# Two-layer trunk: convolution, gated linear attention, biased attention and MLPs

A Trainium2 kernel in Tile, and a series of changes to it. Each change is traced through the code, then its result is given.

The kernel runs 256 tokens through two layers whose weights stream in as blocks of 1024 columns, one block per entry of `steps`. Each block is loaded eight steps ahead into a `raw` slot, split four steps ahead by ScalarE and VectorE into a high and a low F32R part, and multiplied on TensorE into PSUM banks taken from one tag of eight. When a group of steps ends, its `evac` function reads the bank out, and most of the remaining arithmetic is queued in `later`, which `flush` empties after the next sub-step's matmuls. Longer work (norm factors, gates, `gla_pair`, attention heads) consists of generators on `bg`; `advance()` raises `clock[0]` by one, runs at most one generator that is due, and is called four times per step, so until `end_gla` makes further calls, step s, index j reaches count 4s + j + 1. Tile dependencies are recorded in the order in which the code traces the instructions, and a read traced after a write waits for it.

## The inputs

The reference program's inputs, by name, type and shape:

~~~text
x: float32 [1, 256, 2048]
norm_mix_g: float32 [2, 2048]
norm_mlp_g: float32 [2, 2048]
final_norm_g: float32 [2048]
hyb_w_in: float32 [1, 2048, 6160]
conv_w: float32 [1, 3, 1024]
gla_w_gate2: float32 [1, 16, 512]
gla_b_gate: float32 [1, 512]
gla_norm_g: float32 [1, 256]
hyb_w_out: float32 [1, 2048, 2048]
attn_w_qkv: float32 [1, 2048, 6144]
attn_w_o: float32 [1, 2048, 2048]
mlp_w1: float32 [2, 2048, 8192]
mlp_w2: float32 [2, 8192, 2048]
~~~

## The kernel

This version passes the check below.

~~~python
import math
from collections import deque
from contextlib import ExitStack
import numpy as np
import concourse.bass as bass
import concourse.tile as tile
from concourse import mybir
from concourse._compat import with_exitstack
F32 = mybir.dt.float32
F32R = mybir.dt.float32r
U8 = mybir.dt.uint8
AF = mybir.ActivationFunctionType
OP = mybir.AluOpType
AX = mybir.AxisListType
P = 128
T = 256
D = 2048
NK = D // P
HEADS = 16
DH = 128
GH = 4
DK = 128
DV = 256
CONV = 1024
DFF = 8192
NCHUNK = 4
EPS = 1e-6
C_MIX0, C_MLP0, C_MIX1, C_MLP1, C_FIN = 0, 16, 32, 48, 64
C_CONV = 80
C_GLA = 104
N_VEC = 106
class Group:
    def __init__(self, src, first, n, kind, rhs, evac, korder=None):
        self.src, self.first, self.n, self.kind = src, first, n, kind
        self.rhs, self.evac, self.korder = rhs, evac, korder
        self.ps = {}
@with_exitstack
def trunk_kernel(ctx: ExitStack, tc, xin, vecs, w_in, w_gate, w_gate2, w_out, w_qkv, w_o, w1, w2, w2f,
                 cmat, dlmat, masks, out):
    nc = tc.nc
    pe, dve, act, pool = nc.tensor, nc.vector, nc.scalar, nc.gpsimd
    PSUM = bass.MemoryType.PSUM
    const = ctx.enter_context(tc.tile_pool(name="const", bufs=1))
    wts = ctx.enter_context(tc.tile_pool(name="wts", bufs=1))
    tmp = ctx.enter_context(tc.tile_pool(name="tmp", bufs=2))
    psum = ctx.enter_context(tc.tile_pool(name="psum", bufs=8, space=PSUM))
    ctx.enter_context(tc.manual_schedule())
    RAW, WB, LA = 4, 5, 4
    def bank(name):
        return psum.tile([P, 512], F32, tag="ps", name=name)
    vec = const.tile([P, N_VEC], F32, name="vec")
    cm = const.tile([P, 2, P], F32, name="cm")
    ident, cums = cm[:, 0, :], cm[:, 1, :]
    ones = const.tile([P, 1], F32, name="ones")
    x = const.tile([P, NK, T], F32, name="x")
    gpool = tc.alloc_tile_pool(name="gla", bufs=1)
    msk = gpool.tile([P, 8, P], U8, name="msk")
    wg2 = gpool.tile([P, 512], F32, name="wg2")
    ap_ = {}
    def end_gla():
        while bg:
            advance()
        gpool.release()
        ap_["p"] = ctx.enter_context(tc.tile_pool(name="att", bufs=2, reuse_waits="tile"))
        ap_["dl"] = ap_["p"].tile([P, 2, 384], F32, bufs=1, name="dl")
        act.dma_start(ap_["dl"], dlmat)
    act.dma_start(vec, vecs)
    dve.memset(ones, 1.0)
    act.activation(tmp.tile([P, 8], F32, tag="rv", name="first")[:, :1], ones, AF.Copy)
    steps = []
    def add(g):
        for i in range(g.n):
            steps.append((g, i))
    raws, his, los = {}, {}, {}
    def parts(s):
        return (slice(0, 512), slice(512, 1024)) if s == 0 else (slice(0, 1024),)
    def load(s):
        g, i = steps[s]
        raws[s] = wts.tile([P, 1024], F32, tag="raw", bufs=RAW, name=f"raw{s}")
        for c in parts(s):
            nc.sync.dma_start(raws[s][:, c], g.src[g.first + i, :, c])
    def split(s):
        r = raws.pop(s)
        h = his[s] = wts.tile([P, 1024], F32R, tag="wh", bufs=WB, name=f"wh{s}")
        lo = los[s] = wts.tile([P, 1024], F32R, tag="wl", bufs=WB, name=f"wl{s}")
        for c in parts(s):
            act.activation(h[:, c], r[:, c], AF.Copy)
            dve.tensor_tensor(lo[:, c], r[:, c], h[:, c].bitcast(F32), op=OP.subtract)
    def mm(out_, lhsT, rhs, start, stop):
        pe.matmul(out_, lhsT=lhsT, rhs=rhs, start=start, stop=stop, skip_group_check=True)
    def sub_a(g, i, j, wh, wl):
        if j not in g.ps:
            g.ps[j] = bank(f"acc{j}")
        p = g.ps[j]
        for kk in range(2):
            n = 2 * i + kk
            rhs = g.rhs(n)
            c = slice(kk * 512 + j * P, kk * 512 + (j + 1) * P)
            mm(p, wh[:, c], rhs, n == 0, False)
            mm(p[:, T:], wl[:, c], rhs[:, :T], False, n == 15)
    def sub_b(g, i, j, wh, wl):
        tt, kk = divmod(j, 2)
        if tt not in g.ps:
            g.ps[tt] = bank(f"accv{tt}")
        p = g.ps[tt]
        n = 2 * i + kk
        a = g.rhs(n)
        hi, lo = a[:, tt * P:(tt + 1) * P], a[:, T + tt * P:T + (tt + 1) * P]
        c = slice(kk * 512, (kk + 1) * 512)
        mm(p, hi, wh[:, c], n == 0, False)
        mm(p, lo, wh[:, c], False, False)
        mm(p, hi, wl[:, c], False, n == 15)
    def sub_g(g, i, j, wh, wl):
        if 0 not in g.ps:
            g.ps[0] = bank("accg")
        p = g.ps[0]
        for kk in range(2 * j, 2 * j + 2):
            n = 8 * i + kk
            rhs = g.rhs(n)
            c = slice(kk * P, (kk + 1) * P)
            mm(p, wh[:, c], rhs, n == 0, False)
            mm(p[:, T:], wl[:, c], rhs[:, :T], False, n == 15)
    bg = []
    clock = [0]
    def advance():
        clock[0] += 1
        for item in bg:
            if item[1] <= clock[0]:
                wait = next(item[0], None)
                if wait is None:
                    bg.remove(item)
                else:
                    item[1] = clock[0] + wait
                return
    def spawn(gen, after=1):
        bg.append([gen, clock[0] + after])
    xs = {}
    def scale_split(k, col):
        t = const.tile([P, 2 * T], F32R, tag=f"xs{k}", name=f"xs{k}")
        g_ = vec[:, col + k:col + k + 1]
        act.activation(t[:, :T], x[:, k, :], AF.Copy, scale=g_)
        dve.scalar_tensor_tensor(t[:, T:], x[:, k, :], g_, t[:, :T].bitcast(F32),
                                 op0=OP.mult, op1=OP.subtract)
        xs[k] = t
    ssq = {}
    def square_sum(k, first=0):
        if k == first:
            ssq["a"] = const.tile([P, T], F32, tag="ssq", bufs=2, name="ssq")
            act.activation(ssq["a"], x[:, k, :], AF.Square)
            ssq["all"] = [ssq["a"]]
        else:
            sq = tmp.tile([P, T], F32, tag="sq", name="sq")
            act.activation(sq, x[:, k, :], AF.Square)
            dve.tensor_tensor(ssq["a"], ssq["a"], sq, op=OP.add)
    def square_sum_pool(k):
        if k == 0:
            ssq["p"] = const.tile([P, T], F32, tag="ssq", bufs=2, name="ssqp")
            pool.tensor_tensor(ssq["p"], x[:, k, :], x[:, k, :], op=OP.mult)
        else:
            sq = tmp.tile([P, T], F32, tag="sqp", bufs=1, name="sqp")
            pool.tensor_tensor(sq, x[:, k, :], x[:, k, :], op=OP.mult)
            pool.tensor_tensor(ssq["p"], ssq["p"], sq, op=OP.add)
    R = {}
    def rsqrt_cols(dst, src, scale, n):
        v = tmp.tile([P, 8], F32, tag="rv", name="rv")[:, :n]
        a = tmp.tile([P, 8], F32, tag="ra", name="ra")[:, :n]
        dve.tensor_scalar(v, src, scale, EPS, op0=OP.mult, op1=OP.add)
        act.activation(a, v, AF.Sqrt)
        dve.reciprocal(dst, a)
        dve.tensor_tensor(a, dst, dst, op=OP.mult)
        dve.tensor_tensor(a, a, v, op=OP.mult)
        dve.tensor_scalar(a, a, -0.5, 1.5, op0=OP.mult, op1=OP.add)
        dve.tensor_tensor(dst, dst, a, op=OP.mult)
    def norm_factor():
        p = bank("pss")
        for tt in range(2):
            for a in ssq["all"]:
                mm(p[:, tt:tt + 1], a[:, tt * P:(tt + 1) * P], ones, a is ssq["all"][0],
                   a is ssq["all"][-1])
        yield 1
        c = R["c"] = const.tile([P, 2], F32, tag="rc", bufs=2, name="rc")
        rsqrt_cols(c, p[:, :2], 1.0 / D, 2)
        yield 7
        p = bank("prb")
        for tt in range(2):
            pe.matmul(p[:, tt * P:(tt + 1) * P], lhsT=c[:, tt:tt + 1].to_broadcast([P, P]),
                      rhs=ident, start=True, stop=True)
        yield 1
        b = R["b"] = const.tile([P, T], F32, tag="rb", bufs=2, name="rb")
        act.activation(b, p[:, :T], AF.Copy)
        yield 1
    def total(p, tag="u"):
        t = tmp.tile([P, T], F32, tag="t", bufs=3, name="t")
        act.activation(t, p[:, :T], AF.Copy)
        u = tmp.tile([P, T], F32, tag=tag, bufs=4, name=tag)
        dve.tensor_tensor(u, p[:, T:], t, op=OP.add)
        return u
    def split_into(t, v):
        act.activation(t[:, :T], v, AF.Copy)
        dve.tensor_tensor(t[:, T:], v, t[:, :T].bitcast(F32), op=OP.subtract)
    later = deque()
    def flush():
        while later:
            later.popleft()()
    def residual(k, p, col=None, last=False):
        dve.tensor_tensor(x[:, k, :], x[:, k, :], p[:, :T], op=OP.add)
        dve.tensor_tensor(x[:, k, :], x[:, k, :], p[:, T:], op=OP.add)
        if col is not None:
            def rest():
                if last:
                    if k == 0:
                        fp = ctx.enter_context(
                            tc.tile_pool(name="fin", bufs=1, reuse_waits="tile"))
                        xf["x"] = fp.tile([P, NK, T], F32, name="xf")
                    if k == NK - 1:
                        sq = tmp.tile([P, T], F32, tag="sq", name="sq")
                        act.activation(sq, x[:, k, :], AF.Square)
                        ssq["all"].append(sq)
                    else:
                        square_sum(k)
                    act.activation(xf["x"][:, k, :], x[:, k, :], AF.Copy,
                                   scale=vec[:, col + k:col + k + 1])
                else:
                    scale_split(k, col)
                    square_sum(k)
                if k == NK - 1 and not last:
                    spawn(norm_factor(), 15)
            later.append(rest)
    ys = {}
    def y_tile(k):
        ys[k] = const.tile([P, 2 * T], F32R, tag=f"ys{k}", name=f"ys{k}")
        return ys[k]
    gl = {"ended": 0}
    def evac_qk(pair):
        def f(j, p):
            if j == 0:
                gl["q", pair] = gpool.tile([P, 2, T], F32, tag="gq", bufs=2, name="gq")
                gl["k", pair] = gpool.tile([P, 2, T], F32, tag="gk", bufs=2, name="gk")
            u = total(p)
            def rest():
                if j < 2:
                    dve.scalar_tensor_tensor(gl["q", pair][:, j, :], u, DK ** -0.5, R["b"],
                                             op0=OP.mult, op1=OP.mult)
                else:
                    dve.tensor_tensor(gl["k", pair][:, j - 2, :], u, R["b"], op=OP.mult)
                    if j == 3:
                        gl["qk_done", pair] = True
            later.append(rest)
        return f
    def evac_v(store, i):
        def f(tt, p):
            if tt == 0:
                store[i] = (ap_["p"] if ap_ else gpool).tile([P, 2, 512], F32, tag="v", bufs=2, name="v")
            act.activation(store[i][:, tt, :], p, AF.Copy, scale=R["c"][:, tt:tt + 1])
        return f
    def evac_glow(j, p):
        t = total(p)
        ga = gl["ga"] = gpool.tile([32, T], F32, tag="ga", bufs=1, name="ga")
        dve.memset(ga, 1.0)
        dve.tensor_tensor(ga[:16, :], t[:16, :], R["b"][:16, :], op=OP.mult)
        spawn(gates(), 12)
    def gates():
        la = gl["la"] = gpool.tile([P, 2, 512], F32, tag="la", bufs=1, name="la")
        for tt in range(2):
            p = bank("pz")
            pe.matmul(p, lhsT=gl["ga"][:17, tt * P:(tt + 1) * P], rhs=wg2[:17, :],
                      start=True, stop=True)
            yield 2
            e = gpool.tile([P, 512], F32, tag="e", name="e")
            act.activation(e, p, AF.Abs)
            act.activation(e, e, AF.Exp, scale=-1.0)
            act.activation(e, e, AF.Ln, bias=1.0)
            dve.scalar_tensor_tensor(la[:, tt, :], p, 0.0, e, op0=OP.min, op1=OP.subtract)
            yield 1
    def gla_pair(pair):
        while gl["ended"] < pair:
            yield 1
        q, k = gl["q", pair], gl["k", pair]
        la = gl["la"]
        p = bank("pg")
        for h in range(2):
            for tt in range(2):
                c = (2 * pair + h) * P
                pe.matmul(p[:, h * T + tt * P:h * T + (tt + 1) * P], lhsT=la[:, tt, c:c + P],
                          rhs=cums, start=True, stop=True)
        yield 2
        G = gpool.tile([P, 2, T], F32, tag="G", name="G")
        act.activation(G.rearrange("p h t -> p (h t)"), p, AF.Copy)
        yield 2
        AT = gpool.tile([P, 4, P], F32, tag="AT", name="AT")
        dve.memset(AT, 0.0)
        off = gpool.tile([P, 2, P], F32, tag="off", name="off")
        E, W, PS = {}, {}, {}
        def halves(t, b):
            v = t.rearrange("p h (n s b) -> p (h n) s b", s=2, b=b)
            return v[:, :, 0, :], v[:, :, 1, :]
        def expo(lv):
            b = 1 << lv
            e = E[lv] = gpool.tile([P, 2, T], F32, tag="E", bufs=2, name="E")
            if b <= 64:
                g0, g1 = halves(G, b)
                e0, e1 = halves(e, b)
                mid = g0[:, :, b - 1:b].to_broadcast([P, T // b, b])
                dve.tensor_tensor(e0, mid, g0, op=OP.subtract)
                if b < 64:
                    dve.tensor_tensor(e1, g1, mid, op=OP.subtract)
                else:
                    dve.tensor_copy(e1, g1)
            else:
                for h in range(2):
                    g_, e_ = G[:, h, :], e[:, h, :]
                    dve.tensor_scalar(e_[:, 64:128], g_[:, 64:128], -1.0, g_[:, 127:128],
                                      op0=OP.mult, op1=OP.add)
                    dve.tensor_scalar(e_[:, 0:64], g_[:, 0:64], -1.0, g_[:, 63:64],
                                      op0=OP.mult, op1=OP.add)
                    dve.tensor_scalar(e_[:, 0:64], e_[:, 0:64], g_[:, 127:128], None, op0=OP.add)
                    dve.tensor_copy(e_[:, 128:192], g_[:, 128:192])
                    dve.tensor_scalar(e_[:, 192:256], g_[:, 192:256], g_[:, 191:192], None,
                                      op0=OP.add)
        def weigh(lv):
            b = 1 << lv
            w = W[lv] = gpool.tile([P, 2, T], F32, tag="W", bufs=2, name="W")
            e = E.pop(lv)
            for s, src in ((0, k), (1, q)):
                dve.tensor_tensor(halves(w, b)[s], halves(e, b)[s], halves(src, b)[s], op=OP.mult)
        def score(lv):
            p = PS[lv] = bank("psc")
            for h in range(2):
                if lv == 7:
                    w = W[lv]
                    pe.matmul(p[:, h * P:(h + 1) * P], lhsT=w[:, h, :P], rhs=w[:, h, P:],
                              start=True, stop=True)
                else:
                    for tt in range(2):
                        c = slice(tt * P, (tt + 1) * P)
                        l, r = (k, q) if lv < 0 else (W[lv], W[lv])
                        pe.matmul(p[:, (2 * h + tt) * P:(2 * h + tt + 1) * P], lhsT=l[:, h, c],
                                  rhs=r[:, h, c], start=True, stop=True)
        def merge(lv):
            p = PS.pop(lv)
            W.pop(lv, None)
            if lv == 7:
                act.activation(off.rearrange("p h t -> p (h t)"), p[:, :T], AF.Copy)
            else:
                m = msk[:, lv + 1, :].unsqueeze(1).to_broadcast([P, 4, P])
                dve.copy_predicated(AT, m, p.rearrange("p (b t) -> p b t", b=4))
        for st in range(9):
            if st < 8:
                expo(st)
                yield 2
                act.activation(E[st], E[st], AF.Exp)
            yield 2
            score(st - 1)
            yield 1
            if st < 8:
                weigh(st)
            yield 2
            merge(st - 1)
            yield 1
        yield 3
        v = gl["v"][pair]
        for h in range(2):
            po = bank("po")
            for dvt in range(2):
                c = slice(h * DV + dvt * P, h * DV + (dvt + 1) * P)
                o_ = po[:, dvt * T:(dvt + 1) * T]
                mm(o_[:, :P], v[:, 0, c], AT[:, 2 * h, :], True, True)
                mm(o_[:, P:], v[:, 0, c], off[:, h, :], True, False)
                mm(o_[:, P:], v[:, 1, c], AT[:, 2 * h + 1, :], False, True)
                yield 1
            sq = gpool.tile([P, 2, T], F32, tag="E", bufs=2, name="osq")
            act.activation(sq.rearrange("p d t -> p (d t)"), po, AF.Square)
            yield 4
            pss = bank("pos")
            for tt in range(2):
                for dvt in range(2):
                    mm(pss[:, tt:tt + 1], sq[:, dvt, tt * P:(tt + 1) * P], ones, dvt == 0,
                       dvt == 1)
            yield 1
            rc = tmp.tile([P, 2], F32, tag="orc", name="orc")
            rsqrt_cols(rc, pss[:, :2], 1.0 / DV, 2)
            yield 8
            prb = bank("porb")
            for tt in range(2):
                pe.matmul(prb[:, tt * P:(tt + 1) * P], lhsT=rc[:, tt:tt + 1].to_broadcast([P, P]),
                          rhs=ident, start=True, stop=True)
            yield 2
            rb = gpool.tile([P, T], F32, tag="orb", bufs=1, name="orb")
            act.activation(rb, prb[:, :T], AF.Copy)
            y = gpool.tile([P, 2, T], F32, tag="W", bufs=2, name="oy")
            for dvt in range(2):
                n = (2 * pair + h) * 2 + dvt
                dve.scalar_tensor_tensor(y[:, dvt, :], po[:, dvt * T:(dvt + 1) * T],
                                         vec[:, C_GLA + dvt:C_GLA + dvt + 1], rb,
                                         op0=OP.mult, op1=OP.mult)
                dve.tensor_tensor(y[:, dvt, :], y[:, dvt, :], gl["r"][:, n, :], op=OP.mult)
                split_into(y_tile(8 + n), y[:, dvt, :])
                yield 1
        gl["ended"] += 1
    def silu():
        r = gl["r"].rearrange("p n t -> p (n t)")
        act.activation(r, r, AF.Silu)
        yield 1
    def evac_r(half):
        def f(j, p):
            u = total(p)
            n = 4 * half + j
            def rest():
                if n == 0:
                    gl["r"] = gpool.tile([P, 8, T], F32, name="r")
                pool.tensor_tensor(gl["r"][:, n, :], u, R["b"], op=OP.mult)
                if n == 7:
                    spawn(silu(), 4)
            later.append(rest)
        return f
    cv = {}
    def evac_conv(which, half):
        def f(j, p):
            n = 4 * half + j
            if which == "c":
                t = tmp.tile([P, T], F32, tag="t", bufs=3, name="t")
                act.activation(t, p[:, :T], AF.Copy)
                u = cv[n] = gpool.tile([P, T], F32, tag=f"cc{j}", bufs=1, name=f"cc{j}")
                dve.tensor_tensor(u, p[:, T:], t, op=OP.add)
                return
            u = total(p)
            def rest_x():
                pool.tensor_tensor(u, u, cv[n], op=OP.mult)
                pool.tensor_tensor(u, u, R["b2"], op=OP.mult)
                y = cv[n]
                w = [vec[:, C_CONV + i * 8 + n:C_CONV + i * 8 + n + 1] for i in range(3)]
                yield 3
                act.activation(y, u, AF.Copy, scale=w[2])
                yield 2
                for s in (1, 2):
                    dve.scalar_tensor_tensor(y[:, s:], u[:, :T - s], w[2 - s], y[:, s:],
                                             op0=OP.mult, op1=OP.add)
            def rest_b():
                pool.tensor_tensor(u, u, R["b"], op=OP.mult)
                pool.tensor_tensor(u, u, cv[n], op=OP.mult)
                yield 4
                split_into(y_tile(n), u)
            spawn(rest_x() if which == "x" else rest_b())
        return f
    at = {}
    def evac_aqk(pair):
        def f(j, p):
            if j == 0:
                at["q", pair] = ap_["p"].tile([P, 2, T], F32, tag="gq", name="aq")
                at["k", pair] = ap_["p"].tile([P, 2, T], F32, tag="gk", name="ak")
            u = total(p)
            def rest():
                dst = at["q" if j < 2 else "k", pair][:, j % 2, :]
                dve.tensor_tensor(dst, u, R["b"], op=OP.mult)
                if j == 3:
                    (spawn(head(2 * pair), 4), spawn(head(2 * pair + 1), 5))
            later.append(rest)
        return f
    def head(h):
        q, k = at["q", h // 2][:, h % 2, :], at["k", h // 2][:, h % 2, :]
        v = at["v"][h // 4]
        vc = slice((h % 4) * DH, (h % 4 + 1) * DH)
        slope = 2.0 ** (-8.0 * (h + 1) / HEADS)
        bias = ap_["p"].tile([P, 384], F32, tag="bias", name="bias")
        dve.scalar_tensor_tensor(bias, ap_["dl"][:, 0, :], slope, ap_["dl"][:, 1, :], op0=OP.mult, op1=OP.add)
        ps = bank("pqk")
        pe.matmul(ps[:, :P], lhsT=q[:, :P], rhs=k[:, :P], start=True, stop=True)
        pe.matmul(ps[:, P:384], lhsT=q[:, P:], rhs=k, start=True, stop=True)
        yield 1
        st = ap_["p"].tile([P, 3, P], F32, tag="st", name="st")
        sf = st.rearrange("p b t -> p (b t)")
        dve.scalar_tensor_tensor(sf, ps[:, :384], DH ** -0.5, bias, op0=OP.mult, op1=OP.add)
        nm = ap_["p"].tile([P, 3], F32, tag="nm", name="nm")
        dve.tensor_reduce(nm, st, axis=AX.X, op=OP.max, negate=True)
        dve.tensor_tensor(nm[:, 1:2], nm[:, 1:2], nm[:, 2:3], op=OP.min)
        z = ap_["p"].tile([P, 2], F32, tag="z", name="z")
        act.activation(sf[:, :P], sf[:, :P], AF.Exp, bias=nm[:, 0:1], accum_out=z[:, 0:1])
        act.activation(sf[:, P:], sf[:, P:], AF.Exp, bias=nm[:, 1:2], accum_out=z[:, 1:2])
        yield 2
        dve.reciprocal(z, z)
        dve.tensor_scalar(sf[:, :P], sf[:, :P], z[:, 0:1], None, op0=OP.mult)
        dve.tensor_scalar(sf[:, P:], sf[:, P:], z[:, 1:2], None, op0=OP.mult)
        yield 9
        pt = bank("ppt")
        for b in range(3):
            pe.transpose(pt[:, b * P:(b + 1) * P], st[:, b, :], ident)
        yield 1
        pT = ap_["p"].tile([P, 384], F32, tag="pT", name="pT")
        act.activation(pT, pt[:, :384], AF.Copy)
        yield 3
        po = bank("pao")
        mm(po[:, :T], v[:, 0, vc], pT[:, :T], True, False)
        mm(po[:, P:T], v[:, 1, vc], pT[:, T:], False, True)
        yield 1
        y = y_tile(h)
        split_into(y, po[:, :T])
        yield 1
    hs = {}
    def evac_h(i):
        def f(j, p):
            u = total(p)
            n = 4 * i + j
            def rest():
                dve.tensor_tensor(u, u, R["b"], op=OP.mult)
                dve.scalar_tensor_tensor(u, u, 0.0, u, op0=OP.max, op1=OP.mult)
                hs[n] = const.tile([P, 2 * T], F32R, tag=f"ys{n}", name=f"hs{n}")
                split_into(hs[n], u)
            later.append(rest)
        return f
    xf = {}
    def add_mlp(layer, col, last=False):
        per = DFF // NCHUNK // 512
        for c in range(NCHUNK):
            for i in range(per):
                g = (layer * NCHUNK + c) * per + i
                add(Group(w1, g * 8, 8, "a", lambda n: xs[n], evac_h(i)))
            for i in range(4):
                g = (layer * NCHUNK + c) * 4 + i
                fin = c == NCHUNK - 1
                if last and fin and i == 3:
                    for j in range(4):
                        add(Group(w2f, 2 * j, 2, "g", lambda n: hs[n],
                                  lambda _, p, j=j: residual(12 + j, p, col, True)))
                    continue
                add(Group(w2, g * 8, 8, "a", lambda n: hs[n],
                          lambda j, p, i=i, fin=fin: residual(
                              4 * i + j, p, col if fin else None, last and fin)))
    YORDER = [0, 1, 2, 3, 8, 9, 10, 11, 12, 13, 14, 15, 4, 5, 6, 7]
    gl["v"], at["v"] = {}, {}
    X = lambda n: xs[n]
    triggers = {}
    for pair in range(2):
        add(Group(w_in, 32 * pair, 8, "a", X, evac_qk(pair)))
        if pair == 0:
            add(Group(w_gate, 0, 2, "g", X, evac_glow))
        add(Group(w_in, 32 * pair + 8, 8, "b", X, evac_v(gl["v"], pair)))
        triggers[len(steps)] = lambda pair=pair: spawn(gla_pair(pair), 6)
        if pair == 0:
            add(Group(w_in, 16, 8, "a", X, evac_r(0)))
            add(Group(w_in, 24, 8, "a", X, evac_r(1)))
    for half in range(2):
        for i, which in enumerate("cxb"):
            add(Group(w_in, 48 + 8 * (3 * half + i), 8, "a", X, evac_conv(which, half)))
    for i in range(4):
        add(Group(w_out, 8 * i, 8, "a", lambda n: ys[YORDER[n]],
                  lambda j, p, i=i: residual(4 * i + j, p, C_MLP0)))
    triggers[len(steps) + 8 * (DFF // 512 // NCHUNK)] = end_gla
    add_mlp(0, C_MIX1)
    for quad in range(4):
        add(Group(w_qkv, 24 * quad, 8, "b", X, evac_v(at["v"], quad)))
        for s in range(2):
            add(Group(w_qkv, 24 * quad + 8 + 8 * s, 8, "a", X, evac_aqk(2 * quad + s)))
    for i in range(4):
        add(Group(w_o, 8 * i, 8, "a", lambda n: ys[n],
                  lambda j, p, i=i: residual(4 * i + j, p, C_MLP1)))
    add_mlp(1, C_FIN, last=True)
    for i in range(8):
        nc.sync.dma_start(x[:, 2 * i:2 * i + 2, :], xin[:, 2 * i:2 * i + 2, :])
        if i < RAW:
            load(i)
    for s in range(LA):
        for k in (2 * s, 2 * s + 1):
            scale_split(k, C_MIX0)
            square_sum_pool(k)
        split(s)
        load(s + RAW)
    for k in range(2 * LA, NK):
        scale_split(k, C_MIX0)
    act.dma_start(cm, cmat)
    act.dma_start(wg2[:17, :], w_gate2)
    def first_norm():
        for k in range(8, NK):
            square_sum(k, 8)
            yield 1
        ssq["all"] = [ssq["a"], ssq["p"]]
        yield from norm_factor()
        b2 = R["b2"] = const.tile([P, T], F32, name="rb2")
        dve.tensor_tensor(b2, R["b"], R["b"], op=OP.mult)
        yield 1
    spawn(first_norm(), 8)
    def load_masks():
        for i in range(2):
            m = gpool.tile([P, 2, T], F32, tag="E", bufs=2, name="mload")
            mf = m.rearrange("p h t -> p (h t)")
            nc.sync.dma_start(mf, masks[:, 512 * i:512 * (i + 1)])
            pool.tensor_copy(msk[:, 4 * i:4 * i + 4, :].rearrange("p m t -> p (m t)"), mf)
            yield 8
    spawn(load_masks(), 40)
    SUB = {"a": (sub_a, 4), "b": (sub_b, 4), "g": (sub_g, 4)}
    for s, (g, i) in enumerate(steps):
        if s in triggers:
            flush()
            triggers[s]()
        if s + LA < len(steps):
            split(s + LA)
        if s + LA + RAW < len(steps):
            load(s + LA + RAW)
        f, n = SUB[g.kind]
        wh, wl = his.pop(s), los.pop(s)
        for j in range(n):
            f(g, i, j, wh, wl)
            flush()
            if i == g.n - 1:
                if g.kind == "a":
                    g.evac(j, g.ps.pop(j))
                elif g.kind == "b" and j % 2 == 1:
                    g.evac(j // 2, g.ps.pop(j // 2))
                elif g.kind == "g" and j == n - 1:
                    g.evac(0, g.ps.pop(0))
            advance()
    flush()
    while bg:
        advance()
    for _ in norm_factor():
        pass
    xf = xf["x"]
    for i in (6, 0, 1, 7, 2, 3, 4, 5):
        c = slice(2 * i, 2 * i + 2)
        eng = pool if i > 5 else dve
        eng.tensor_tensor(xf[:, c, :], xf[:, c, :],
                          R["b"].unsqueeze(1).to_broadcast([P, 2, T]), op=OP.mult)
    for i in (0, 1, 2, 6, 3, 4, 7, 5):
        c = slice(2 * i, 2 * i + 2)
        nc.sync.dma_start(out[:, c, :], xf[:, c, :])
def _blocks(w):
    n = w.shape[1] // 512
    return np.ascontiguousarray(
        w.reshape(8, 2, P, n, 512).transpose(3, 0, 2, 1, 4)).reshape(n * 8, P, 1024)
def _constants():
    i = np.arange(P)
    cm = np.zeros((P, 2, P), np.float32)
    cm[:, 0] = np.eye(P)
    cm[:, 1] = ((i[:, None] <= i[None, :]) & (i[:, None] // 64 == i[None, :] // 64)) / 16.0
    dl = np.zeros((P, 2, 3, P), np.float32)
    for b, (q0, k0) in enumerate(((0, 0), (P, 0), (P, P))):
        d = (q0 + i)[:, None] - (k0 + i)[None, :]
        n = (d >= 0) * ((d <= 128) * 1 + (d % 4 == 0) * 1 + (d % 16 == 0) * 1)
        dl[:, 0, b] = np.where(n > 0, -d, 0)
        dl[:, 1, b] = np.where(n > 0, np.log(np.maximum(n, 1)), -1e30)
    m = np.zeros((P, 8, P), np.float32)
    m[:, 0] = np.eye(P)
    for lv in range(7):
        b = 1 << lv
        same = i[:, None] // (2 * b) == i[None, :] // (2 * b)
        m[:, lv + 1] = same & ((i[:, None] // b) % 2 == 0) & ((i[None, :] // b) % 2 == 1)
    return cm, dl.reshape(P, 2, 384), m.reshape(P, 1024)
def _layout(x, norm_mix_g, norm_mlp_g, final_norm_g, hyb_w_in, conv_w, gla_w_gate2, gla_b_gate,
            gla_norm_g, hyb_w_out, attn_w_qkv, attn_w_o, mlp_w1, mlp_w2):
    f = lambda a: np.asarray(a)
    col = lambda v: f(v).reshape(-1, P).T
    a = {}
    a["xin"] = np.ascontiguousarray(f(x)[0].T.reshape(NK, P, T).transpose(1, 0, 2))
    a["vecs"] = np.ascontiguousarray(np.concatenate(
        [col(norm_mix_g[0]), col(norm_mlp_g[0]), col(norm_mix_g[1]), col(norm_mlp_g[1]),
         col(final_norm_g), col(conv_w[0][0]), col(conv_w[0][1]), col(conv_w[0][2]),
         col(gla_norm_g[0])], axis=1))
    w = f(hyb_w_in[0])
    ab, ac, ax, q, k, v, r, g = np.split(w, np.cumsum([1024] * 3 + [512] * 2 + [1024] * 2), axis=1)
    parts = []
    for pr in range(2):
        c = slice(pr * 256, pr * 256 + 256)
        parts += [q[:, c], k[:, c], v[:, pr * 512:pr * 512 + 512]] + [r] * (pr == 0)
    for h in range(2):
        c = slice(h * 512, h * 512 + 512)
        parts += [ac[:, c], ax[:, c], ab[:, c]]
    a["w_in"] = _blocks(np.concatenate(parts, axis=1))
    gp = np.zeros((2, P, 8, P), np.float32)
    gp[..., :16] = g.reshape(2, 8, P, 16).transpose(0, 2, 1, 3)
    a["w_gate"] = gp.reshape(2, P, 1024)
    a["w_gate2"] = np.concatenate([f(gla_w_gate2[0]), f(gla_b_gate[0])[None]], axis=0)
    wo = f(hyb_w_out[0]).reshape(NK, P, D)
    a["w_out"] = _blocks(wo[[0, 1, 2, 3, 8, 9, 10, 11, 12, 13, 14, 15, 4, 5, 6, 7]].reshape(D, D))
    w = f(attn_w_qkv[0])
    parts = []
    for quad in range(4):
        parts.append(w[:, 4096 + quad * 512:4096 + quad * 512 + 512])
        for s in range(2):
            c = quad * 512 + s * 256
            parts += [w[:, c:c + 256], w[:, 2048 + c:2048 + c + 256]]
    a["w_qkv"] = _blocks(np.concatenate(parts, axis=1))
    a["w_o"] = _blocks(f(attn_w_o[0]))
    a["w1"] = np.concatenate([_blocks(f(mlp_w1[l])) for l in range(2)])
    a["w2"] = np.concatenate([_blocks(f(mlp_w2[l]).reshape(NCHUNK, D, D)[c])
                              for l in range(2) for c in range(NCHUNK)])[:-8]
    a["w2f"] = np.ascontiguousarray(
        f(mlp_w2[1])[-D:, -512:].reshape(2, 8, P, 4, P).transpose(3, 0, 2, 1, 4)).reshape(8, P, 1024)
    a["cmat"], a["dlmat"], a["masks"] = _constants()
    return a
_ORDER = ["xin", "vecs", "w_in", "w_gate", "w_gate2", "w_out", "w_qkv", "w_o", "w1", "w2", "w2f",
          "cmat", "dlmat", "masks"]
def kernel(**inputs):
    import concourse.bacc as bacc
    from concourse.bass_utils import run_bass_kernel_spmd
    nc = bacc.Bacc("TRN2", target_bir_lowering=False, num_devices=1)
    arrays = {n: np.ascontiguousarray(v) for n, v in _layout(**inputs).items()}
    aps = {n: nc.dram_tensor(n, arrays[n].shape, mybir.dt.from_np(arrays[n].dtype),
                             kind="ExternalInput").ap() for n in _ORDER}
    out = nc.dram_tensor("out_dram", (P, NK, T), F32, kind="ExternalOutput").ap()
    with tile.TileContext(nc) as tc:
        trunk_kernel(tc, **aps, out=out)
    r = run_bass_kernel_spmd(nc, [arrays], core_ids=[0])
    o = r.results[0]["out_dram"]
    return np.ascontiguousarray(o.transpose(2, 1, 0)).reshape(1, T, D)
~~~

## The check

Each version is built for the chip and then run in the instruction-level simulator with its race detector on. The run must end, and the outputs must be finite and agree with the reference within bounds. A version can fail by a data race (a PSUM bank conflict among them), a semaphore race, a deadlock, NaN or inf, wrong values, a read of memory that it has not written, or a refusal by the build. The simulator fills memory that was never written with NaN and refuses most reads of bytes that still belong to an earlier tile. Tile gives a tile its slot at its first write; tiles of one tag take their slots in the order in which the code first writes them, while other ready work may be reordered; a deadlock over slots is found when the kernel is built.

## Change 1, to the kernel above

~~~diff
--- before.py
+++ after.py
@@ -388,29 +388,23 @@
             rb = gpool.tile([P, T], F32, tag="orb", bufs=1, name="orb")
             act.activation(rb, prb[:, :T], AF.Copy)
             y = gpool.tile([P, 2, T], F32, tag="W", bufs=2, name="oy")
+            dve.tensor_tensor(y, po.rearrange("p (d t) -> p d t", d=2),
+                              rb.unsqueeze(1).to_broadcast([P, 2, T]), op=OP.mult)
             for dvt in range(2):
                 n = (2 * pair + h) * 2 + dvt
-                dve.scalar_tensor_tensor(y[:, dvt, :], po[:, dvt * T:(dvt + 1) * T],
-                                         vec[:, C_GLA + dvt:C_GLA + dvt + 1], rb,
-                                         op0=OP.mult, op1=OP.mult)
-                dve.tensor_tensor(y[:, dvt, :], y[:, dvt, :], gl["r"][:, n, :], op=OP.mult)
+                dve.tensor_tensor(y[:, dvt, :], y[:, dvt, :], gl["r", n], op=OP.mult)
                 split_into(y_tile(8 + n), y[:, dvt, :])
                 yield 1
         gl["ended"] += 1
-    def silu():
-        r = gl["r"].rearrange("p n t -> p (n t)")
-        act.activation(r, r, AF.Silu)
-        yield 1
     def evac_r(half):
         def f(j, p):
             u = total(p)
             n = 4 * half + j
             def rest():
-                if n == 0:
-                    gl["r"] = gpool.tile([P, 8, T], F32, name="r")
-                pool.tensor_tensor(gl["r"][:, n, :], u, R["b"], op=OP.mult)
-                if n == 7:
-                    spawn(silu(), 4)
+                r = gl["r", n] = gpool.tile([P, T], F32, tag=f"r{n}", bufs=1, name=f"r{n}")
+                dve.tensor_tensor(u, u, R["b"], op=OP.mult)
+                act.activation(r, u, AF.Silu)
+                act.activation(r, r, AF.Copy, scale=vec[:, C_GLA + n % 2:C_GLA + n % 2 + 1])
             later.append(rest)
         return f
     cv = {}
~~~

The change replaces the single `gl["r"]` tile and its `silu()` with eight tiles `gl["r", n]`, activated and scaled by the `C_GLA` column in `evac_r`, and forms `y` from `po` and `rb` in one multiply. Two things are to be checked: whether each `gl["r", n]` is written before `gla_pair` reads it, and whether column `n % 2` is the gain that index `dvt` requires.

The two `evac_r` groups are steps 18–25 and 26–33. Their `rest` calls pass through `later`, and the last one, n = 7, is flushed at step 34, j = 0, before count 137. `gla_pair(0)` is spawned at count 72 with a delay of 6 and starts at 78. Its waits up to the multiply sum to 2 + 2 + 64 + 6 + 3 + 17 = 94, so `gl["r", n]` is first read at count 172 or later. Each of the eight tiles has its own tag and slot. All are written by then, and the multiply waits on the recorded ScalarE writes.

In `gla_pair`, `n = (2 * pair + h) * 2 + dvt`, and the first term is even, so n % 2 equals `dvt`. `evac_r` scales tile n by `vec[:, C_GLA + n % 2:C_GLA + n % 2 + 1]`, which is column `C_GLA + dvt`. The scale follows Silu in its own activation. `y` therefore collects `po`, `rb`, the gain and Silu of r, the same four factors as the removed lines.

Verdict: it passes the check.

Result: the version passed the check.

## Change 2, to the kernel above

~~~diff
--- before.py
+++ after.py
@@ -79,13 +79,15 @@
         raws[s] = wts.tile([P, 1024], F32, tag="raw", bufs=RAW, name=f"raw{s}")
         for c in parts(s):
             nc.sync.dma_start(raws[s][:, c], g.src[g.first + i, :, c])
-    def split(s):
+    def split_high(s):
+        his[s] = wts.tile([P, 1024], F32R, tag="wh", bufs=WB, name=f"wh{s}")
+        for c in parts(s):
+            act.activation(his[s][:, c], raws[s][:, c], AF.Copy)
+    def split_low(s):
         r = raws.pop(s)
-        h = his[s] = wts.tile([P, 1024], F32R, tag="wh", bufs=WB, name=f"wh{s}")
-        lo = los[s] = wts.tile([P, 1024], F32R, tag="wl", bufs=WB, name=f"wl{s}")
+        los[s] = wts.tile([P, 1024], F32R, tag="wl", bufs=WB, name=f"wl{s}")
         for c in parts(s):
-            act.activation(h[:, c], r[:, c], AF.Copy)
-            dve.tensor_tensor(lo[:, c], r[:, c], h[:, c].bitcast(F32), op=OP.subtract)
+            dve.tensor_tensor(los[s][:, c], r[:, c], his[s][:, c].bitcast(F32), op=OP.subtract)
     def mm(out_, lhsT, rhs, start, stop):
         pe.matmul(out_, lhsT=lhsT, rhs=rhs, start=start, stop=stop, skip_group_check=True)
     def sub_a(g, i, j, wh, wl):
@@ -245,8 +247,16 @@
                     dve.tensor_tensor(gl["k", pair][:, j - 2, :], u, R["b"], op=OP.mult)
                     if j == 3:
                         gl["qk_done", pair] = True
-            later.append(rest)
+            if pair == 0:
+                spawn(after_norm(rest))
+            else:
+                later.append(rest)
         return f
+    def after_norm(f):
+        while "b" not in R:
+            yield 1
+        f()
+        yield 1
     def evac_v(store, i):
         def f(tt, p):
             if tt == 0:
@@ -357,6 +367,9 @@
             yield 2
             merge(st - 1)
             yield 1
+        if pair == 0:
+            r = gl["r"].rearrange("p n t -> p (n t)")
+            act.activation(r, r, AF.Silu)
         yield 3
         v = gl["v"][pair]
         for h in range(2):
@@ -397,10 +410,6 @@
                 split_into(y_tile(8 + n), y[:, dvt, :])
                 yield 1
         gl["ended"] += 1
-    def silu():
-        r = gl["r"].rearrange("p n t -> p (n t)")
-        act.activation(r, r, AF.Silu)
-        yield 1
     def evac_r(half):
         def f(j, p):
             u = total(p)
@@ -409,8 +418,6 @@
                 if n == 0:
                     gl["r"] = gpool.tile([P, 8, T], F32, name="r")
                 pool.tensor_tensor(gl["r"][:, n, :], u, R["b"], op=OP.mult)
-                if n == 7:
-                    spawn(silu(), 4)
             later.append(rest)
         return f
     cv = {}
@@ -429,16 +436,16 @@
                 pool.tensor_tensor(u, u, R["b2"], op=OP.mult)
                 y = cv[n]
                 w = [vec[:, C_CONV + i * 8 + n:C_CONV + i * 8 + n + 1] for i in range(3)]
+                yield 3 + 2 * j
+                act.activation(y, u, AF.Copy, scale=w[2])
                 yield 3
-                act.activation(y, u, AF.Copy, scale=w[2])
-                yield 2
                 for s in (1, 2):
                     dve.scalar_tensor_tensor(y[:, s:], u[:, :T - s], w[2 - s], y[:, s:],
                                              op0=OP.mult, op1=OP.add)
             def rest_b():
                 pool.tensor_tensor(u, u, R["b"], op=OP.mult)
                 pool.tensor_tensor(u, u, cv[n], op=OP.mult)
-                yield 4
+                yield 4 + 2 * j
                 split_into(y_tile(n), u)
             spawn(rest_x() if which == "x" else rest_b())
         return f
@@ -554,30 +561,34 @@
         add(Group(w_o, 8 * i, 8, "a", lambda n: ys[n],
                   lambda j, p, i=i: residual(4 * i + j, p, C_MLP1)))
     add_mlp(1, C_FIN, last=True)
-    for i in range(8):
+    def load_x(i):
         nc.sync.dma_start(x[:, 2 * i:2 * i + 2, :], xin[:, 2 * i:2 * i + 2, :])
-        if i < RAW:
-            load(i)
+    def first_scale(i):
+        for k in (2 * i, 2 * i + 1):
+            scale_split(k, C_MIX0)
+            if k < 8:
+                square_sum_pool(k)
+    for i in range(RAW):
+        load_x(i)
+        load(i)
     for s in range(LA):
-        for k in (2 * s, 2 * s + 1):
-            scale_split(k, C_MIX0)
-            square_sum_pool(k)
-        split(s)
+        first_scale(s)
+        split_high(s)
+        split_low(s)
+        load_x(s + 4)
         load(s + RAW)
-    for k in range(2 * LA, NK):
-        scale_split(k, C_MIX0)
     act.dma_start(cm, cmat)
     act.dma_start(wg2[:17, :], w_gate2)
     def first_norm():
         for k in range(8, NK):
             square_sum(k, 8)
-            yield 1
+            yield 2
         ssq["all"] = [ssq["a"], ssq["p"]]
         yield from norm_factor()
         b2 = R["b2"] = const.tile([P, T], F32, name="rb2")
         dve.tensor_tensor(b2, R["b"], R["b"], op=OP.mult)
         yield 1
-    spawn(first_norm(), 8)
+    spawn(first_norm(), 10)
     def load_masks():
         for i in range(2):
             m = gpool.tile([P, 2, T], F32, tag="E", bufs=2, name="mload")
@@ -591,14 +602,19 @@
         if s in triggers:
             flush()
             triggers[s]()
+        if s < 4:
+            first_scale(s + 4)
         if s + LA < len(steps):
-            split(s + LA)
-        if s + LA + RAW < len(steps):
-            load(s + LA + RAW)
+            split_high(s + LA)
         f, n = SUB[g.kind]
         wh, wl = his.pop(s), los.pop(s)
         for j in range(n):
             f(g, i, j, wh, wl)
+            if j == 1:
+                if s + LA < len(steps):
+                    split_low(s + LA)
+                if s + LA + RAW < len(steps):
+                    load(s + LA + RAW)
             flush()
             if i == g.n - 1:
                 if g.kind == "a":
~~~

The change splits `split` into two calls, interleaves startup scaling with the steps, defers the first `evac_qk` through `after_norm`, and moves Silu into `gla_pair`. Two things are to be checked: whether the pending `u` tiles are read before `evac_glow` needs a fifth `u` and `R["b"]`, and whether all eight slices of `gl["r"]` are written before the Silu in `gla_pair` is issued.

`first_norm` starts at count 10, squares eight blocks two counts apart, writes `R["b"]` at 35 and ends at 37. `evac_qk` fills all four `u` slots in step 7, and four `after_norm` generators hold them. `advance` runs the first due item in the list, so the first `rest` is traced at 38. `evac_glow` is called at step 9, j = 3, between counts 39 and 40. Its `total` writes the fifth `u`, which takes the slot whose reader was traced at 38, and `R["b"]` exists. The other three `rest` calls come at 41, 43 and 45, long before `evac_r` first calls `total` at step 25.

Slice 7 of `gl["r"]` is written by the flush at step 34, j = 0, before count 137. `gla_pair(0)` starts at 78, and 2 + 2 + 64 + 6 = 74 counts of waiting precede its Silu, so Silu is traced no earlier than 152. The first multiply by `gl["r"]` follows 20 counts later, and pair 1 first waits for `gl["ended"]`. Silu covers eight finished slices, once.

Verdict: it passes the check.

Result: the version passed the check.

## Change 3, to the kernel above

~~~diff
--- before.py
+++ after.py
@@ -558,21 +558,23 @@
         nc.sync.dma_start(x[:, 2 * i:2 * i + 2, :], xin[:, 2 * i:2 * i + 2, :])
         if i < RAW:
             load(i)
+    act.dma_start(cm, cmat)
+    act.dma_start(wg2[:17, :], w_gate2)
+    for i in range(2):
+        m = gpool.tile([P, 2, T], F32, tag="E", bufs=2, name="mload")
+        mf = m.rearrange("p h t -> p (h t)")
+        act.dma_start(mf, masks[:, 512 * i:512 * (i + 1)])
+        dve.tensor_copy(msk[:, 4 * i:4 * i + 4, :].rearrange("p m t -> p (m t)"), mf)
     for s in range(LA):
         for k in (2 * s, 2 * s + 1):
             scale_split(k, C_MIX0)
-            square_sum_pool(k)
         split(s)
         load(s + RAW)
     for k in range(2 * LA, NK):
         scale_split(k, C_MIX0)
-    act.dma_start(cm, cmat)
-    act.dma_start(wg2[:17, :], w_gate2)
+    for k in range(NK):
+        square_sum(k)
     def first_norm():
-        for k in range(8, NK):
-            square_sum(k, 8)
-            yield 1
-        ssq["all"] = [ssq["a"], ssq["p"]]
         yield from norm_factor()
         b2 = R["b2"] = const.tile([P, T], F32, name="rb2")
         dve.tensor_tensor(b2, R["b"], R["b"], op=OP.mult)
~~~

The change issues the constant and mask loads early, computes every square with `square_sum` before the main loop, and leaves the `load_masks` spawn in place. Two things are to be checked: whether the `mload` tiles and both writes of `msk` stay ordered with the other `E` tiles and the reads in `merge`, and whether `ssq["all"]` covers all sixteen blocks when `norm_factor` reads it.

Tag `E` has two slots. The early loop writes two `mload` tiles, and each is read by one `dve.tensor_copy` into half of `msk`. `load_masks` writes two more at counts 40 and 48, each waiting until a slot is released by its copy. `gla_pair(0)` starts at 78 and its first `expo` is traced at 82, so all four `mload` tiles precede the level tiles. The copies on `pool` store the same eight masks again, and the recorded write-after-write places them behind the VectorE copies. The first `merge` reads `msk` at 89, after both.

`square_sum(0)` creates `ssq["a"]` and sets `ssq["all"]` to a list of that one tile. The calls for k = 1 to 15 each square a block into `sq` and add it to the same tile in place. This loop is traced before the main loop, and `norm_factor` first runs at count 8. With one list entry, the first and the last element coincide, so each `pss` column is one matmul with both start and stop. All sixteen blocks are in it, none twice.

Verdict: it passes the check.

Result: the version passed the check.

## Change 4, to the kernel above

~~~diff
--- before.py
+++ after.py
@@ -258,7 +258,7 @@
         ga = gl["ga"] = gpool.tile([32, T], F32, tag="ga", bufs=1, name="ga")
         dve.memset(ga, 1.0)
         dve.tensor_tensor(ga[:16, :], t[:16, :], R["b"][:16, :], op=OP.mult)
-        spawn(gates(), 12)
+        spawn(gates(), 4)
     def gates():
         la = gl["la"] = gpool.tile([P, 2, 512], F32, tag="la", bufs=1, name="la")
         for tt in range(2):
@@ -317,6 +317,7 @@
                     dve.tensor_copy(e_[:, 128:192], g_[:, 128:192])
                     dve.tensor_scalar(e_[:, 192:256], g_[:, 192:256], g_[:, 191:192], None,
                                       op0=OP.add)
+            act.activation(e, e, AF.Exp)
         def weigh(lv):
             b = 1 << lv
             w = W[lv] = gpool.tile([P, 2, T], F32, tag="W", bufs=2, name="W")
@@ -344,18 +345,18 @@
             else:
                 m = msk[:, lv + 1, :].unsqueeze(1).to_broadcast([P, 4, P])
                 dve.copy_predicated(AT, m, p.rearrange("p (b t) -> p b t", b=4))
-        for st in range(9):
-            if st < 8:
+        for st in range(-1, 11):
+            if 0 <= st < 8:
                 expo(st)
-                yield 2
-                act.activation(E[st], E[st], AF.Exp)
+            yield 1
+            if -1 <= st - 2 < 8:
+                score(st - 2)
+            yield 1
+            if 0 <= st - 1 < 8:
+                weigh(st - 1)
             yield 2
-            score(st - 1)
-            yield 1
-            if st < 8:
-                weigh(st)
-            yield 2
-            merge(st - 1)
+            if -1 <= st - 2 < 8:
+                merge(st - 2)
             yield 1
         yield 3
         v = gl["v"][pair]
~~~

The change starts `gates` sooner, puts the exponential inside `expo`, and runs `expo`, `weigh`, `score` and `merge` of successive levels as a shorter software pipeline. Two things are to be checked: whether two slots each of `E` and `W` suffice for the levels in flight, and whether `silu()` is issued before the earlier finish of `gla_pair` reads `gl["r"]`.

In iteration st, `expo(st)` writes `E[st]` while `E[st-1]` still awaits `weigh(st - 1)` later in that iteration. `E[st-2]` was last read by `weigh(st - 2)` one iteration earlier. So two tiles of tag `E` are in use, and the new one takes a released slot. For `W`, `weigh(st - 1)` writes its tile after `score(st - 2)` of the same iteration has read `W[st-2]`; `W[st-3]` was last read by `score(st - 3)` in iteration st − 1. Two slots suffice there as well, and every release is traced before the write that needs it.

The `rest` for n = 7 is flushed at step 34, j = 0, with the count at 136, so `silu()` is due at 140. `gla_pair(0)` starts at 78, enters the loop at 82 and spends twelve iterations of 5 counts, leaving at 142. At 140 it is not due, since its last resumption at 139 yielded 2, so `silu()` runs then. The first multiply by `gl["r"]` comes at 142 + 3 + 17 = 162, after Silu.

Verdict: it passes the check.

Result: the version passed the check.

## Change 5, on top of change 2

~~~diff
--- before.py
+++ after.py
@@ -45,7 +45,7 @@
     tmp = ctx.enter_context(tc.tile_pool(name="tmp", bufs=2))
     psum = ctx.enter_context(tc.tile_pool(name="psum", bufs=8, space=PSUM))
     ctx.enter_context(tc.manual_schedule())
-    RAW, WB, LA = 4, 5, 4
+    RAW, WB, LA, WARM = 4, 5, 4, 5
     def bank(name):
         return psum.tile([P, 512], F32, tag="ps", name=name)
     vec = const.tile([P, N_VEC], F32, name="vec")
@@ -67,6 +67,11 @@
     act.dma_start(vec, vecs)
     dve.memset(ones, 1.0)
     act.activation(tmp.tile([P, 8], F32, tag="rv", name="first")[:, :1], ones, AF.Copy)
+    busy = tmp.tile([P, T], F32, tag="sqp", bufs=1, name="busy")
+    pool.memset(busy, 0.0)
+    p = bank("warm")
+    for _ in range(WARM):
+        pe.matmul(p[:, :T], lhsT=busy[:, :P], rhs=busy, start=True, stop=True)
     steps = []
     def add(g):
         for i in range(g.n):
@@ -175,8 +180,8 @@
         dve.tensor_tensor(dst, dst, a, op=OP.mult)
     def norm_factor():
         p = bank("pss")
-        for tt in range(2):
-            for a in ssq["all"]:
+        for a in ssq["all"]:
+            for tt in range(2):
                 mm(p[:, tt:tt + 1], a[:, tt * P:(tt + 1) * P], ones, a is ssq["all"][0],
                    a is ssq["all"][-1])
         yield 1
@@ -190,6 +195,7 @@
         yield 1
         b = R["b"] = const.tile([P, T], F32, tag="rb", bufs=2, name="rb")
         act.activation(b, p[:, :T], AF.Copy)
+        R["ps"] = p
         yield 1
     def total(p, tag="u"):
         t = tmp.tile([P, T], F32, tag="t", bufs=3, name="t")
@@ -317,16 +323,21 @@
                 else:
                     dve.tensor_copy(e1, g1)
             else:
-                for h in range(2):
-                    g_, e_ = G[:, h, :], e[:, h, :]
-                    dve.tensor_scalar(e_[:, 64:128], g_[:, 64:128], -1.0, g_[:, 127:128],
-                                      op0=OP.mult, op1=OP.add)
-                    dve.tensor_scalar(e_[:, 0:64], g_[:, 0:64], -1.0, g_[:, 63:64],
-                                      op0=OP.mult, op1=OP.add)
-                    dve.tensor_scalar(e_[:, 0:64], e_[:, 0:64], g_[:, 127:128], None, op0=OP.add)
-                    dve.tensor_copy(e_[:, 128:192], g_[:, 128:192])
-                    dve.tensor_scalar(e_[:, 192:256], g_[:, 192:256], g_[:, 191:192], None,
-                                      op0=OP.add)
+                gs = gpool.tile([P, 2, 1], F32, name="gs")
+                dve.tensor_tensor(gs, G[:, :, 63:64], G[:, :, 127:128], op=OP.add)
+                gl["gs"] = gs
+        def exp(lv):
+            e = E[lv]
+            if lv < 7:
+                act.activation(e, e, AF.Exp)
+                return
+            act.activation(e[:, :, 128:192], G[:, :, 128:192], AF.Exp)
+            for h in range(2):
+                g_, e_ = G[:, h, :], e[:, h, :]
+                act.activation(e_[:, :64], g_[:, :64], AF.Exp, scale=-1.0, bias=gl["gs"][:, h, :])
+                act.activation(e_[:, 64:128], g_[:, 64:128], AF.Exp, scale=-1.0,
+                               bias=g_[:, 127:128])
+                act.activation(e_[:, 192:], g_[:, 192:], AF.Exp, bias=g_[:, 191:192])
         def weigh(lv):
             b = 1 << lv
             w = W[lv] = gpool.tile([P, 2, T], F32, tag="W", bufs=2, name="W")
@@ -358,7 +369,7 @@
             if st < 8:
                 expo(st)
                 yield 2
-                act.activation(E[st], E[st], AF.Exp)
+                exp(st)
             yield 2
             score(st - 1)
             yield 1
@@ -566,7 +577,7 @@
     def first_scale(i):
         for k in (2 * i, 2 * i + 1):
             scale_split(k, C_MIX0)
-            if k < 8:
+            if k < 12:
                 square_sum_pool(k)
     for i in range(RAW):
         load_x(i)
@@ -580,15 +591,15 @@
     act.dma_start(cm, cmat)
     act.dma_start(wg2[:17, :], w_gate2)
     def first_norm():
-        for k in range(8, NK):
-            square_sum(k, 8)
+        for k in range(12, NK):
+            square_sum(k, 12)
             yield 2
         ssq["all"] = [ssq["a"], ssq["p"]]
         yield from norm_factor()
         b2 = R["b2"] = const.tile([P, T], F32, name="rb2")
         dve.tensor_tensor(b2, R["b"], R["b"], op=OP.mult)
         yield 1
-    spawn(first_norm(), 10)
+    spawn(first_norm(), 16)
     def load_masks():
         for i in range(2):
             m = gpool.tile([P, 2, T], F32, tag="E", bufs=2, name="mload")
@@ -630,13 +641,14 @@
     for _ in norm_factor():
         pass
     xf = xf["x"]
-    for i in (6, 0, 1, 7, 2, 3, 4, 5):
-        c = slice(2 * i, 2 * i + 2)
-        eng = pool if i > 5 else dve
+    cuts = [0, 1, 2, 4, 6, 8, 10, 12, 14, 16]
+    for i in (7, 0, 1, 2, 3, 8, 4, 5, 6):
+        c = slice(cuts[i], cuts[i + 1])
+        eng, b = (pool, R["b"]) if i > 6 else (dve, R["ps"][:, :T])
         eng.tensor_tensor(xf[:, c, :], xf[:, c, :],
-                          R["b"].unsqueeze(1).to_broadcast([P, 2, T]), op=OP.mult)
-    for i in (0, 1, 2, 6, 3, 4, 7, 5):
-        c = slice(2 * i, 2 * i + 2)
+                          b.unsqueeze(1).to_broadcast([P, cuts[i + 1] - cuts[i], T]), op=OP.mult)
+    for i in (0, 1, 2, 3, 7, 4, 5, 8, 6):
+        c = slice(cuts[i], cuts[i + 1])
         nc.sync.dma_start(out[:, c, :], xf[:, c, :])
 def _blocks(w):
     n = w.shape[1] // 512
~~~

The change adds warm-up matmuls, swaps the loops over `tt` and `ssq["all"]` in `norm_factor`, computes level 7 exponentials with activation biases, and rearranges the final scaling. Two things are to be checked: whether each column of `pss` keeps its partial sum until its second matmul adds to it, and whether `exp(7)` writes every column of `E[7]` with the factors the old code gave.

With the loops swapped, a list of two tiles gives four matmuls into one bank: tile 0 to column 0 with start, tile 0 to column 1 with start, tile 1 to column 0, tile 1 to column 1. The Trainium skill's page "PSUM — Partial Sum Buffer" states that a start clears the written bits of the whole 2 KiB bank in the quadrants it writes, and that a later matmul overwrites where the bit is clear. The second matmul clears column 0's bit, so the third replaces tile 0's sum. Column 1's bit is set, so the fourth adds. Nothing in the kernel guards against this, and `mm` passes `skip_group_check=True`.

In the last norm, `ssq["a"]` holds blocks 0–14 and the appended `sq` holds block 15. Tokens 0–127 are then scaled by one block's sum out of sixteen, a factor about four times too large. The first norm likewise loses blocks 12–15.

`exp(7)` writes columns 128–191 for both heads and the other three ranges per head, with biases `gs`, `g_[:, 127:128]` and `g_[:, 191:192]`. Those are the old exponents, so that place holds.

Verdict: it gives wrong values.

Result: the version gave wrong values.

~~~text
output 0 (1, 256, 2048): relative error 2.203e+00 (under 2e-2 is asked for); farthest at (0, 125, 2): 141.29446411132812 for 32.491573333740234
~~~

## Change 6, on top of change 2

~~~diff
--- before.py
+++ after.py
@@ -45,7 +45,7 @@
     tmp = ctx.enter_context(tc.tile_pool(name="tmp", bufs=2))
     psum = ctx.enter_context(tc.tile_pool(name="psum", bufs=8, space=PSUM))
     ctx.enter_context(tc.manual_schedule())
-    RAW, WB, LA = 4, 5, 4
+    RAW, WB, LA, WARM = 4, 5, 4, 5
     def bank(name):
         return psum.tile([P, 512], F32, tag="ps", name=name)
     vec = const.tile([P, N_VEC], F32, name="vec")
@@ -67,6 +67,11 @@
     act.dma_start(vec, vecs)
     dve.memset(ones, 1.0)
     act.activation(tmp.tile([P, 8], F32, tag="rv", name="first")[:, :1], ones, AF.Copy)
+    busy = tmp.tile([P, T], F32, tag="sqp", bufs=1, name="busy")
+    pool.memset(busy, 0.0)
+    p = bank("warm")
+    for _ in range(WARM):
+        pe.matmul(p[:, :T], lhsT=busy[:, :P], rhs=busy, start=True, stop=True)
     steps = []
     def add(g):
         for i in range(g.n):
@@ -190,6 +195,7 @@
         yield 1
         b = R["b"] = const.tile([P, T], F32, tag="rb", bufs=2, name="rb")
         act.activation(b, p[:, :T], AF.Copy)
+        R["ps"] = p
         yield 1
     def total(p, tag="u"):
         t = tmp.tile([P, T], F32, tag="t", bufs=3, name="t")
@@ -317,16 +323,21 @@
                 else:
                     dve.tensor_copy(e1, g1)
             else:
-                for h in range(2):
-                    g_, e_ = G[:, h, :], e[:, h, :]
-                    dve.tensor_scalar(e_[:, 64:128], g_[:, 64:128], -1.0, g_[:, 127:128],
-                                      op0=OP.mult, op1=OP.add)
-                    dve.tensor_scalar(e_[:, 0:64], g_[:, 0:64], -1.0, g_[:, 63:64],
-                                      op0=OP.mult, op1=OP.add)
-                    dve.tensor_scalar(e_[:, 0:64], e_[:, 0:64], g_[:, 127:128], None, op0=OP.add)
-                    dve.tensor_copy(e_[:, 128:192], g_[:, 128:192])
-                    dve.tensor_scalar(e_[:, 192:256], g_[:, 192:256], g_[:, 191:192], None,
-                                      op0=OP.add)
+                gs = gpool.tile([P, 2, 1], F32, name="gs")
+                dve.tensor_tensor(gs, G[:, :, 63:64], G[:, :, 127:128], op=OP.add)
+                gl["gs"] = gs
+        def exp(lv):
+            e = E[lv]
+            if lv < 7:
+                act.activation(e, e, AF.Exp)
+                return
+            act.activation(e[:, :, 128:192], G[:, :, 128:192], AF.Exp)
+            for h in range(2):
+                g_, e_ = G[:, h, :], e[:, h, :]
+                act.activation(e_[:, :64], g_[:, :64], AF.Exp, scale=-1.0, bias=gl["gs"][:, h, :])
+                act.activation(e_[:, 64:128], g_[:, 64:128], AF.Exp, scale=-1.0,
+                               bias=g_[:, 127:128])
+                act.activation(e_[:, 192:], g_[:, 192:], AF.Exp, bias=g_[:, 191:192])
         def weigh(lv):
             b = 1 << lv
             w = W[lv] = gpool.tile([P, 2, T], F32, tag="W", bufs=2, name="W")
@@ -358,7 +369,7 @@
             if st < 8:
                 expo(st)
                 yield 2
-                act.activation(E[st], E[st], AF.Exp)
+                exp(st)
             yield 2
             score(st - 1)
             yield 1
@@ -566,7 +577,7 @@
     def first_scale(i):
         for k in (2 * i, 2 * i + 1):
             scale_split(k, C_MIX0)
-            if k < 8:
+            if k < 12:
                 square_sum_pool(k)
     for i in range(RAW):
         load_x(i)
@@ -580,15 +591,15 @@
     act.dma_start(cm, cmat)
     act.dma_start(wg2[:17, :], w_gate2)
     def first_norm():
-        for k in range(8, NK):
-            square_sum(k, 8)
+        for k in range(12, NK):
+            square_sum(k, 12)
             yield 2
         ssq["all"] = [ssq["a"], ssq["p"]]
         yield from norm_factor()
         b2 = R["b2"] = const.tile([P, T], F32, name="rb2")
         dve.tensor_tensor(b2, R["b"], R["b"], op=OP.mult)
         yield 1
-    spawn(first_norm(), 10)
+    spawn(first_norm(), 16)
     def load_masks():
         for i in range(2):
             m = gpool.tile([P, 2, T], F32, tag="E", bufs=2, name="mload")
@@ -630,13 +641,14 @@
     for _ in norm_factor():
         pass
     xf = xf["x"]
-    for i in (6, 0, 1, 7, 2, 3, 4, 5):
-        c = slice(2 * i, 2 * i + 2)
-        eng = pool if i > 5 else dve
+    cuts = [0, 1, 2, 4, 6, 8, 10, 12, 14, 16]
+    for i in (7, 0, 1, 2, 3, 8, 4, 5, 6):
+        c = slice(cuts[i], cuts[i + 1])
+        eng, b = (pool, R["b"]) if i > 6 else (dve, R["ps"][:, :T])
         eng.tensor_tensor(xf[:, c, :], xf[:, c, :],
-                          R["b"].unsqueeze(1).to_broadcast([P, 2, T]), op=OP.mult)
-    for i in (0, 1, 2, 6, 3, 4, 7, 5):
-        c = slice(2 * i, 2 * i + 2)
+                          b.unsqueeze(1).to_broadcast([P, cuts[i + 1] - cuts[i], T]), op=OP.mult)
+    for i in (0, 1, 2, 3, 7, 4, 5, 8, 6):
+        c = slice(cuts[i], cuts[i + 1])
         nc.sync.dma_start(out[:, c, :], xf[:, c, :])
 def _blocks(w):
     n = w.shape[1] // 512
~~~

The change adds warm-up matmuls on `busy`, computes level 7 exponentials with activation biases, gives GpSimd twelve square sums, and recuts the final scaling, part of which reads `R["ps"]`. Two things are to be checked: whether `exp(7)` fills all of `E[7]` with the factors the old code gave, and whether the bank in `R["ps"]` still holds the last norm factors when VectorE reads it.

The old level 7 code formed −g + g63 + g127 for columns 0–63, −g + g127 for 64–127, g for 128–191 and g + g191 for 192–255, then applied Exp. `expo(7)` now stores g63 + g127 in `gs`. `exp(7)` writes columns 128–191 of both heads in one call, then three ranges per head: scale −1 with bias `gl["gs"][:, h, :]`, scale −1 with bias `g_[:, 127:128]`, and bias `g_[:, 191:192]`. All 256 columns are written with the same factors before `weigh(7)` reads them.

`R["ps"]` is the `prb` bank, and its two 128-column halves are written by two matmuls. The final `norm_factor()` runs after `while bg:` has emptied the list, and its `prb` is the last tile taken from tag `ps`, so its slot is not handed on. VectorE multiplies slices 0–6 by `R["ps"][:, :T]`, waiting on the matmuls. Slices 7 and 8 go to GpSimd, which by the Trainium skill's page "PSUM — Partial Sum Buffer" cannot access PSUM, and they use `R["b"]` in SBUF. The nine cuts cover blocks 0–15.

Verdict: it passes the check.

Result: the version passed the check.

## Change 7, on top of change 6

~~~diff
--- before.py
+++ after.py
@@ -369,7 +369,7 @@
             if st < 8:
                 expo(st)
                 yield 2
-                exp(st)
+                act.activation(E[st], E[st], AF.Exp)
             yield 2
             score(st - 1)
             yield 1
@@ -378,9 +378,6 @@
             yield 2
             merge(st - 1)
             yield 1
-        if pair == 0:
-            r = gl["r"].rearrange("p n t -> p (n t)")
-            act.activation(r, r, AF.Silu)
         yield 3
         v = gl["v"][pair]
         for h in range(2):
@@ -421,6 +418,10 @@
                 split_into(y_tile(8 + n), y[:, dvt, :])
                 yield 1
         gl["ended"] += 1
+    def silu():
+        r = gl["r"].rearrange("p n t -> p (n t)")
+        act.activation(r, r, AF.Silu)
+        yield 1
     def evac_r(half):
         def f(j, p):
             u = total(p)
@@ -429,6 +430,8 @@
                 if n == 0:
                     gl["r"] = gpool.tile([P, 8, T], F32, name="r")
                 pool.tensor_tensor(gl["r"][:, n, :], u, R["b"], op=OP.mult)
+                if n == 7:
+                    spawn(silu(), 4)
             later.append(rest)
         return f
     cv = {}
~~~

The change replaces the `exp(st)` call in `gla_pair` with an in-place Exp on `E[st]` for every level, and moves Silu back into a spawned `silu()`. Two things are to be checked: whether `E[7]` holds its complete exponents when the in-place Exp reads it, and whether the spawned `silu()` is issued before `gla_pair` reads `gl["r"]`.

For level 7, `expo` takes its `else` branch: it creates `E[7]` but writes only `gs`, the [P, 2, 1] sum of columns 63 and 127. In the version it starts from, all 256 columns of `E[7]` are then written by `exp(7)` from `G`. The new line is `act.activation(E[st], E[st], AF.Exp)`. For levels 0 to 6 VectorE has filled both halves, so the read is covered. At st = 7 this activation is the tile's first access, and its input has never been written.

A tile receives its slot at its first write, which is this same instruction's output. The input therefore addresses bytes that an earlier tile of the two-slot tag `E` left there, and the read is refused. A chip would exponentiate those stale values and spoil `W[7]` and `off`.

Slice 7 of `gl["r"]` is flushed at count 136, which makes `silu()` due at 140. `gla_pair(0)` takes 140 for its level 7 Exp, `silu()` follows at 141, and the first multiply would come at 172. The fault lies at the first place alone.

Verdict: it reads memory that it has not written, or goes out of bounds.

Result: the version read memory that it had not written, or went out of bounds.

~~~text
RuntimeError: Attempt to read data for sbuf tensor E_1193 (id: 225) accessed memory that's potentially conflicting with
  - E_1057 (line 315, id: 201)
~~~

## Change 8, to the kernel above

~~~diff
--- before.py
+++ after.py
@@ -245,8 +245,16 @@
                     dve.tensor_tensor(gl["k", pair][:, j - 2, :], u, R["b"], op=OP.mult)
                     if j == 3:
                         gl["qk_done", pair] = True
-            later.append(rest)
+            if pair == 0:
+                spawn(after_norm(rest))
+            else:
+                later.append(rest)
         return f
+    def after_norm(f):
+        while "b" not in R:
+            yield 1
+        f()
+        yield 1
     def evac_v(store, i):
         def f(tt, p):
             if tt == 0:
~~~

The change defers the final step of `evac_qk` for pair 0 to a spawned `after_norm`, which waits until `R["b"]` exists, instead of appending it to `later`. Two things are to be checked: whether the spawned steps release the four `u` slots before later `total` calls need them, and whether `gl["q", 0]` and `gl["k", 0]` are complete before `gla_pair` reads them.

`first_norm` starts at count 8, squares its eight blocks by 15 and writes `R["b"]` at 25. `evac_qk` calls `total` at step 7, j = 0 to 3, with the count at 28 to 31, and fills the four `u` slots. Each `after_norm` finds `"b"` in `R` at its first resumption, runs `f()` and uses one more count to end. The four `rest` calls are thus traced at 29, 31, 33 and 35. The next `total` belongs to `evac_glow` at step 9, j = 3, after count 39. All four `u` tiles have had their only reader traced by then, so the fifth takes a slot that is released.

`evac_qk` creates `gl["q", 0]` and `gl["k", 0]` at j = 0. The four `rest` calls write slices 0 and 1 of each, the last at 35. `gla_pair(0)` is spawned at step 18 with count 72 and starts at 78; `score(-1)`, its first reader of q and k, is traced at 86. Both tiles are complete, and those matmuls wait on the recorded VectorE writes.

Verdict: it passes the check.

Result: the version passed the check.
